# A change to a kernel

A Trainium2 kernel in raw Bass. Each change is traced through the code before it is run; then its result is given, and at the end why.

## The inputs

From the reference program:

~~~python
D_MODEL = 1024
BATCH = 1
SEQ = 256
DEPTH = 2
N_BRANCH = 4
BRANCH_W = 512
NORM_EPS = 1e-6
LRU_HEADS = 8
LRU_HD = BRANCH_W // LRU_HEADS
CONV_W = 4
LRU_C = 8.0
S5_GROUP = 16
S5_GROUPS = BRANCH_W // S5_GROUP
S5_STATE = 64
RET_HEADS = 4
RET_HD = BRANCH_W // RET_HEADS
RET_CHUNK = 128
RET_ROPE_BASE = 10000.0
NSA_HEADS = 8
NSA_KV_HEADS = 2
NSA_HD = BRANCH_W // NSA_HEADS
NSA_GQA = NSA_HEADS // NSA_KV_HEADS
CMP_LEN = 32
CMP_STRIDE = 16
CMP_HIDDEN = 256
SLC_BLOCK = 64
SLC_TOPK = 16
WIN = 512
Q_BLOCK = 128
ROPE_THETA = 500000.0
ROPE_DIM = NSA_HD // 4
FORCE_SCORE = 1e4
NEG = -1e30
NSA_KV_W = 6 * NSA_KV_HEADS * NSA_HD
IN_SIZES = (BRANCH_W, BRANCH_W, 3 * BRANCH_W, NSA_HEADS * NSA_HD, NSA_KV_W, 3 * NSA_HEADS,
            N_BRANCH * BRANCH_W, N_BRANCH * D_MODEL)
D_IN = sum(IN_SIZES)
kernel_name = 'hybrid_lru_s5_retention_nsa_block'
~~~

The reference program's inputs, by name, type and shape:

~~~text
x: float32 [1, 256, 1024]
norm_g: float32 [2, 1024]
w_in: float32 [2, 1024, 10008]
lru_conv_w: float32 [2, 4, 512]
lru_conv_b: float32 [2, 512]
lru_wa: float32 [2, 8, 64, 64]
lru_ba: float32 [2, 512]
lru_wx: float32 [2, 8, 64, 64]
lru_bx: float32 [2, 512]
lru_lambda: float32 [2, 512]
s5_lambda_re: float32 [2, 32, 64]
s5_lambda_im: float32 [2, 32, 64]
s5_b_re: float32 [2, 32, 64, 16]
s5_b_im: float32 [2, 32, 64, 16]
s5_c_re: float32 [2, 32, 16, 64]
s5_c_im: float32 [2, 32, 16, 64]
s5_log_dt: float32 [2, 32]
s5_d: float32 [2, 512]
s5_w_glu: float32 [2, 512, 1024]
s5_b_glu: float32 [2, 1024]
nsa_pos_k: float32 [2, 32, 64]
nsa_pos_v: float32 [2, 32, 64]
nsa_ck_w1: float32 [2, 2048, 256]
nsa_ck_w2: float32 [2, 256, 64]
nsa_cv_w1: float32 [2, 2048, 256]
nsa_cv_w2: float32 [2, 256, 64]
w_branch: float32 [2, 4, 512, 1024]
w_out: float32 [2, 1024, 1024]
final_norm_g: float32 [1024]
~~~

## The kernel

This version passes the check below. Parts that the changes do not touch are left out, as marked.

~~~python
import math
from contextlib import ExitStack
import numpy as np
import concourse.bass as bass
from concourse import mybir
P = 128
D = 1024
T = 256
TT = T // P
DEPTH = 2
BW = 512
KD = D // P
# ... lines 13 to 63 left out
V_NORM, V_CONV, V_CONVB, V_BA, V_BX, V_LAM, V_D, V_BGLU, V_LR, V_LI, V_DT, V_ROWS = (
    0, 8, 24, 28, 32, 36, 40, 44, 52, 68, 96, 112)
PER_LAYER = {
# ... lines 67 to 78 left out
    "rs_ready": 4, "rstd": 2, "rvar": 1, "sq": 4, "th_ready": 1, "th_sin": 3, "trig_done": 6, "u_ready": 1,
    "unit_used": 73, "v0_ready": 1, "v_ready": 2, "var": 2, "vbd_ready": 1, "vecT": 2, "vec_ready": 1,
    "vectors_loaded": 208, "vk_ready": 2, "vlo_done": 44, "wT_done": 4, "wT_ready": 4, "w_ready": 2,
    "wbd_ready": 2, "wl_loaded": 64, "xT_done": 4, "x_half": 3, "xc_ready": 1, "y_done": 2, "y_ready": 2,
# ... lines 83 to 100 left out
def shape_constants():
# ... lines 102 to 106 left out
    def rope(pos, base, rot):
        half = rot // 2
        inv = (f32(base) ** (-np.arange(half, dtype=f32) * f32(2.0) / f32(rot))).astype(f32)
# ... lines 110 to 135 left out
def hybrid_trunk(nc, a, out):
    f32, f32r = mybir.dt.float32, mybir.dt.float32r
    ALU, ACT, AX = mybir.AluOpType, mybir.ActivationFunctionType, mybir.AxisListType.X
    ctx = ExitStack()
    with ctx:
        def sb(name, shape, dt=f32):
            return ctx.enter_context(nc.sbuf_tensor(name, shape, dt))
        sems, sem_names = [], []
        def sem(name):
            sem_names.append(name)
            sems.append(ctx.enter_context(nc.semaphore(name)))
            return sems[-1]
        const = sb("const", [P, N_CONST])
        x = sb("x", [P, TT, D])
        raw = sb("raw", [P, N_RAW, 1024])
        w_hi = sb("w_hi", [P, N_SPLIT, 1024], f32r)
        w_lo = sb("w_lo", [P, N_SPLIT, 1024], f32r)
# ... lines 153 to 158 stand in the diff
        mt = sb("mt", [P, 2, TT, 512])
        gate = sb("gate", [P, 2, KB, T])
        rows = sb("rows", [P, P])
        rows2 = sb("rows2", [32, P])
        dt_in = sb("dt_in", [P, 2])
        vec = sb("vec", [P, V_ROWS])
        pos = sb("pos", [P, 2, 16])
        small = sb("small", [P, 30, 16])
        wa = sb("wa", [P, KB, P])
        wx = sb("wx", [P, KB, P])
        cw2 = sb("cw2", [P, 2, 2, HD])
        s5x = sb("s5x", [P, 4096])
        powers = sb("powers", [P, 2, LC, NS5])
        u_s5 = sb("u_s5", [P, KB, T])
# ... lines 173 to 182 left out
        st = sb("st", [P, 96])
# ... lines 184 to 220 left out
        merged_flat = merged[:, :, :].rearrange("p a n -> p (a n)")
# ... lines 222 to 259 left out
        g_row = kd[:, :, :, :, :, :].rearrange("p a y h u d -> p (a y h u d)")
        x_loaded, const_loaded = [sem("x_loaded0"), sem("x_loaded1")], sem("const_loaded")
        b_loaded, c_loaded, wl_loaded, cw1_loaded, cw_loaded = (sem(n) for n in (
            "b_loaded", "c_loaded", "wl_loaded", "cw1_loaded", "cw_loaded"))
        raw_loaded = [sem(f"raw_loaded{i}") for i in range(N_RAW)]
        hi_done, lo_done, vlo_done, unit_used = sem("hi_done"), sem("lo_done"), sem("vlo_done"), sem("unit_used")
        chunk_done = sem("chunk_done")
        evacuated = [sem("evacuated0"), sem("evacuated1")]
        dve_order = sem("dve_order")
        xT_done = sem("xT_done")
        hhi_done, hlo_done, hfull_done = sem("hhi_done"), sem("hlo_done"), sem("hfull_done")
        lam_abs, lam_exp, dt_exp, mag_arg, mag_exp = (sem(n) for n in ("lam_abs", "lam_exp", "dt_exp", "mag_arg", "mag_exp"))
        th_ready, th_sin = sem("th_ready"), sem("th_sin")
        w_ready, wbd_ready, wT_done, wT_ready = (sem(n) for n in ("w_ready", "wbd_ready", "wT_done", "wT_ready"))
        bb_ready, cT_done, v0_ready, v_ready, vk_ready, u_ready = (sem(n) for n in (
            "bb_ready", "cT_done", "v0_ready", "v_ready", "vk_ready", "u_ready"))
        ang_ready, trig_done, dec_ready, bu_done, bu_used, h_done = (sem(n) for n in (
            "ang_ready", "trig_done", "dec_ready", "bu_done", "bu_used", "h_done"))
        kp_done, kern_ready, y_done, y_ready = (sem(n) for n in ("kp_done", "kern_ready", "y_done", "y_ready"))
        z_arg, z_tanh, z_ready, z_hi, z_lo = (sem(n) for n in ("z_arg", "z_tanh", "z_ready", "z_hi", "z_lo"))
        cmp_read, cmpT_done, blk_ready = (sem(n) for n in ("cmp_read", "cmpT_done", "blk_ready"))
        hid_tm_ready, hidT_done, hid_arg, hid_tanh, hid_ready = (sem(n) for n in (
            "hid_tm_ready", "hidT_done", "hid_arg", "hid_tanh", "hid_ready"))
        gate_tanh, mt_free = (sem(n) for n in ("gate_tanh", "mt_free"))
        yg_ready, yg_hi, yg_lo = (sem(n) for n in ("yg_ready", "yg_hi", "yg_lo"))
        xc_ready, lru_mm, lru_act, lru_m2, lru_sqrt = (sem(n) for n in ("xc_ready", "lru_mm", "lru_act", "lru_m2", "lru_sqrt"))
        rope_ready, qkT_done, qkT_ready = sem("rope_ready"), sem("qkT_done"), sem("qkT_ready")
        rs_done, rs_ready, ro_done, rvar, rrstd, rn_ready, rnT_done, yr_ready = (sem(n) for n in (
            "rs_done", "rs_ready", "ro_done", "rvar", "rrstd", "rn_ready", "rnT_done", "yr_ready"))
        nrope_ready, nT_done, nT_ready = (sem(n) for n in (
            "nrope_ready", "nT_done", "nT_ready"))
        cw_done, kc_ready, vbd_ready, kcT_done, kcT_ready = (sem(n) for n in (
            "cw_done", "kc_ready", "vbd_ready", "kcT_done", "kcT_ready"))
        cs_done, cs_sub, cs_exp, cp_ready, cpT_done, cpT_ready, co_done, no_cmp = (sem(n) for n in (
            "cs_done", "cs_sub", "cs_exp", "cp_ready", "cpT_done", "cpT_ready", "co_done", "no_cmp"))
        at_even, at_s, at_max, at_exp, at_pT, at_pT_ready, at_o, at_no = (sem(n) for n in (
            "at_even", "at_s", "at_max", "at_exp", "at_pT", "at_pT_ready", "at_o", "at_no"))
        noT_done, nk_read, nq_read = sem("noT_done"), sem("nk_read"), sem("nq_read")
        mT_done, mhi_done, mlo_done = sem("mT_done"), sem("mhi_done"), sem("mlo_done")
        out_token, x_half = sem("out_token"), sem("x_half")
# ... lines 300 to 306 stand in the diff
                self.engine, self.l = engine, l
            def wait_ge(self, s, n):
                self.engine.wait_ge(s, n + self.l * per_layer[s.num])
        raw_target = []
        _count = [0] * N_RAW
        for u, (c, _, _, _) in enumerate(UNITS):
            _count[u % N_RAW] += 32 if c == CHUNK["cmp"] else 16
            raw_target.append(_count[u % N_RAW])
        def ch(name):
            return CHUNK[name] + 1
        def wait_unit_read(eng, u):
            c = UNITS[u][0]
            if u + 1 == UNIT_END[c]:
                eng.wait_ge(chunk_done, c + 1)
            else:
                eng.wait_ge(unit_used, UNIT_USED[u])
        def wait_slot_read(engine, l, s):
            if s >= N_SPLIT:
                wait_unit_read(Layer(engine, l), SPLIT_UNITS[s - N_SPLIT])
            elif l and UNITS[SPLIT_UNITS[s - N_SPLIT]][0] == CHUNK["out_1b"]:
                Layer(engine, l - 1).wait_ge(out_token, TT)
            elif l:
                wait_unit_read(Layer(engine, l - 1), SPLIT_UNITS[s - N_SPLIT])
# ... lines 330 to 340 left out
        def cw1(n):
            return merged[:, n, :] if n < 2 else mt[:, n - 2].rearrange("p a n -> p (a n)")
# ... lines 343 to 346 left out
        def bc(ap, shape):
            return ap.to_broadcast(shape)
        def load_unit(sp, u, l, signal):
# ... lines 350 to 357 left out
            half = 512 * int(name[4] if kind == "out" else name[-1]) if kind in ("merge", "branch", "out") else 0
# ... lines 359 to 371 left out
            elif kind == "merge":
                w_in(COL_MERGE + D * GATE_OF[name[6:-2]] + half, w)
# ... lines 374 to 376 left out
            elif kind == "branch":
                load(dst, a["w_branch"][l][GATE_OF[name[7:-2]]][k * P:(k + n) * P, half:half + w])
            else:
                load(dst, a["w_out"][l][k * P:(k + n) * P, half:half + w])
        def load_vectors(queue, l, names):
            def load(dst, src):
                queue.dma_start(dst, src).then_inc(vectors_loaded, 16)
# ... lines 384 to 406 left out
        def expand_dt(dve, l):
            Layer(dve, l).wait_ge(vectors_loaded, VECTORS_ALL)
            nc.vector.tensor_copy(rows[V_DT:V_ROWS, :].rearrange("p (g n) -> p g n", g=2),
                                  bc(dt_in[V_DT:V_ROWS, :].unsqueeze(2), [16, 2, 64])).then_inc(dt_rows, 1)
        def turn_vectors(pe, l):
            Layer(pe, l).wait_ge(dt_rows, 1)
# ... lines 413 to 415 left out
        def keep_vectors(dve, l):
            Layer(dve, l).wait_ge(vecT, 2)
# ... lines 418 to 420 left out
        def squares(half, t):
            e = slice(512 * half, 512 * half + 512)
            nc.scalar.activation(merged[:, t, e], x[:, t, e], ACT.Square,
                                 accum_out=st[:, 4 + 2 * half + t:5 + 2 * half + t]).then_inc(sq, 1)
        def mean_of_first_half(dve, l, link):
            Layer(dve, l).wait_ge(sq, TT if l else 2 * TT)
            link(nc.vector.tensor_scalar(st[:, 0:2], st[:, 4:6], 1.0 / D, EPS, ALU.mult, ALU.add))
        def mean_square(dve, l, t):
            Layer(dve, l).wait_ge(sq, TT + t + 1)
            nc.vector.scalar_tensor_tensor(st[:, t:t + 1], st[:, 6 + t:7 + t], 1.0 / D, st[:, t:t + 1],
                                           ALU.mult, ALU.add).then_inc(var, 1)
        def inverse_root(gp, l, t):
            Layer(gp, l).wait_ge(var, t + 1)
            nc.gpsimd.tensor_tensor(st[:, 2 + t:3 + t], st[:, t:t + 1], m_half[:, 0:1], ALU.pow).then_inc(rstd, 1)
        def scaled_identity(dve, l, t):
            Layer(dve, l).wait_ge(rstd, t + 1)
            nc.vector.tensor_scalar(diag[:, t, :], ident, st[:, 2 + t:3 + t], None, ALU.mult).then_inc(diag_done, 1)
        def turn_x(pe, l, t):
            Layer(pe, l).wait_ge(diag_done, t + 1)
# ... lines 440 to 445 left out
        with nc.Block() as block:
            for l in range(DEPTH):
                @block.sync
                def _(queue):
                    sp = Layer(queue, l)
                    def load_cw1(name):
                        for n in range(4):
                            queue.dma_start(cw1(n).rearrange("p (k n) -> p k n", k=4),
                                         a[f"nsa_{name}_w1"][l][512 * n:512 * n + 512, :].rearrange("(k p) n -> p k n", p=P)
                                         ).then_inc(cw1_loaded, 16)
                    def prefetch(u):
                        if l:
                            wait_low(Layer(queue, l - 1), NU - N_RAW + u)
                        load_unit(queue, u, l, raw_loaded[u])
                    if l == 0:
                        queue.dma_start(x[:, 0, :], a["x"][0][0:P, :]).then_inc(x_loaded[0], 16)
                        queue.dma_start(const[:, 0:P], a["constants"][:, 0:P]).then_inc(ident_loaded, 16)
                        queue.dma_start(x[:, 1, :], a["x"][0][P:T, :]).then_inc(x_loaded[1], 16)
                        sp.wait_ge(cleared, 1)
                        load_vectors(queue, 0, VECTORS_A)
                        prefetch(0)
                        prefetch(1)
                        queue.dma_start(const[:, P:N_CONST], a["constants"][:, P:N_CONST]).then_inc(const_loaded, 16)
# ... lines 469 to 471 left out
                    else:
                        for u in range(N_RAW):
                            prefetch(u)
                        Layer(queue, l - 1).wait_ge(mT_done, 2)
                    for f, name in enumerate(("s5_b_re", "s5_b_im")):
                        queue.dma_start(b_nat[:, f], a[name][l].rearrange("(s g) n c -> (g n) s c", g=2)).then_inc(b_loaded, 16)
                    for f, name in enumerate(("s5_c_re", "s5_c_im")):
                        for g in range(2):
                            queue.dma_start(c_nat[:, f, :, g], a[name][l].rearrange("(q r) c n -> (r c) q n", q=KB)).then_inc(c_loaded, 16)
                    cw1_at = {UNIT_END[CHUNK["ret_v"]] + 1: "ck", UNIT_END[CHUNK["gate_s5"]] + 2: "cv"}
                    for u in range(N_RAW, NU):
# ... lines 483 to 490 left out
                        if u == UNIT_END[CHUNK["nsa_kv"]]:
                            for tile, name in ((wa, "lru_wa"), (wx, "lru_wx")):
                                for g in range(2):
                                    queue.dma_start(tile[64 * g:64 * g + 64, :, 64 * g:64 * g + 64],
                                                 a[name][l].rearrange("(t g) i j -> g i t j", g=2)[g]).then_inc(wl_loaded, 16)
                            for m, name in enumerate(("nsa_ck_w2", "nsa_cv_w2")):
                                queue.dma_start(cw2[:, m], a[name][l].rearrange("(k p) d -> p k d", p=P)).then_inc(cw_loaded, 16)
                        if u == UNIT_END[CHUNK["merge_nsa_0"]]:
                            sp.wait_ge(nT_done, 2)
                            if l + 1 < DEPTH:
                                load_vectors(queue, l + 1, VECTORS_A + VECTORS_B)
                            else:
                                queue.dma_start(g_row, a["final_norm_g"].unsqueeze(0).to_broadcast([P, D])).then_inc(g_loaded, 16)
                        if u - N_RAW in SPLIT_UNITS:
                            wait_low(sp, u - N_RAW)
                        else:
# ... lines 507 to 517 stand in the diff
                    def zero_blocks(pool):
                        pool.memset(gate[:, :, :, :], 0.0)
                        pool.memset(cols(4096, 2560), 0.0).then_inc(blocks_zero, 1)
                    if l == 0:
                        pool.memset(diag[:, 0, :], 0.0)
                        pool.memset(rows[:], 0.0).then_inc(cleared, 1)
                        pool.memset(half_pi[:, :], math.pi / 2)
                        pool.memset(m_half[:, :], -0.5)
                        pool.memset(wa[:], 0.0)
                        pool.memset(wx[:], 0.0).then_inc(cleared, 1)
                        pool.wait_ge(cleared, 2)
                        pool.memset(s5_h[:, :, :, 0:1], 0.0).then_inc(cleared, 1)
                        zero_blocks(pool)
                        for t in range(TT):
                            inverse_root(pool, 0, t)
# ... lines 533 to 546 left out
                    nc.gpsimd.tensor_tensor(st[:, 88:96], st[:, 80:88], m_half[:, :], ALU.pow).then_inc(rrstd, 1)
                    split_lo(NU)
                    if l + 1 < DEPTH:
# ... lines 550 to 555 left out
                def _(scalar):
                    act = Layer(scalar, l)
                    done = [splits(UNIT_END[CHUNK["u_s5"]])]
                    def run(out_, in_, func, signal=None, **kw):
                        i = nc.scalar.activation(out_, in_, func, **kw)
                        if signal is not None:
                            i.then_inc(signal, 1)
                    def cast_units(upto):
                        for s in range(done[0], splits(upto)):
# ... lines 565 to 568 left out
                            run(w_hi[:, slot(s, l), 0:n * w], raw[:, u % N_RAW, 0:n * w], ACT.Copy, hi_done)
                        done[0] = max(done[0], splits(upto))
                    def cast_input(s, u):
                        Layer(scalar, s).wait_ge(raw_loaded[u], raw_target[u])
                        wait_slot_read(scalar, s, u)
                        run(w_hi[:, slot(u, s), :], raw[:, u, :], ACT.Copy, hi_done)
# ... lines 575 to 577 left out
                    def parameters(s):
                        stage = Layer(scalar, s)
                        stage.wait_ge(lam_abs, 1)
                        run(S(1)[:, 0:4], S(0)[:, 0:4], ACT.Exp, lam_exp, scale=-1.0)
# ... lines 582 to 588 left out
                        run(S(14), S(13), ACT.Sin, th_sin, bias=half_pi[:, 0:1], scale=-1.0)
                        run(S(15), S(12), ACT.Sin, th_sin)
                    if l == 0:
                        scalar.wait_ge(cleared, 1)
                        load_vectors(scalar, 0, VECTORS_B)
                        for t in range(TT):
                            scalar.wait_ge(x_loaded[t], 16)
                            for half in range(2):
                                squares(half, t)
# ... lines 598 to 603 left out
                    for k in range(KD):
                        if k % 2 == 0:
                            act.wait_ge(xT_done, k // 2 + 1)
                        run(h_hi[:, k, :], M[:, k // 2, (k % 2) * T:(k % 2 + 1) * T], ACT.Copy, hhi_done,
                            scale=vec[:, V_NORM + k:V_NORM + k + 1])
# ... lines 609 to 611 left out
                    for k in range(KD):
                        run(h_full[:, k, :], M[:, k // 2, (k % 2) * T:(k % 2 + 1) * T], ACT.Copy, hfull_done,
                            scale=vec[:, V_NORM + k:V_NORM + k + 1])
                    def trig(h):
# ... lines 616 to 619 left out
                        run(cos_sin[:, 1], ang_a, ACT.Sin, trig_done, scale=TURN)
                        act.wait_ge(trig_done, 3 * h + 2)
                        run(cos_sin[:, 0], ang_r, ACT.Sin, trig_done, scale=-TURN, bias=half_pi[:, 0:1])
                        run(ang_a[:, :, 1:NC5], bc(S(2)[:, HS * h:HS * h + HS].unsqueeze(2), [P, HS, NC5 - 1]), ACT.Copy)
                        run(ang_a[:, :, 0:1], S(2)[:, HS * h:HS * h + HS].unsqueeze(2), ACT.Copy, dec_ready, scale=0.0)
                    def spread_w(h):
# ... lines 626 to 630 left out
                        for g in range(2):
                            r = slice(64 * g, 64 * g + 64)
                            run(wbd[r, :, :, 0, g, :], bb[r, :, HS * h:HS * h + HS, :], ACT.Copy)
                            for f in range(2):
                                run(wbd[r, f, :, 1:LC, g, :], w_sum[h][f][r].rearrange("p (s e c) -> p s e c", s=HS, e=LC - 1),
                                    ACT.Copy, wbd_ready if f and g else None)
                    def keep_wT(h, f):
# ... lines 638 to 641 left out
                        run(wT[:, f].rearrange("p s n -> p (s n)"), MF[:, at:at + 1024], ACT.Copy, wT_ready)
                    def keep_v0():
                        act.wait_ge(cT_done, 1)
                        if l:
                            Layer(scalar, l - 1).wait_ge(x_half, 3)
                        for f in range(2):
                            for g in range(2):
                                r = slice(64 * g, 64 * g + 64)
                                run(v0[r, f].rearrange("p (b s) c -> p b s c", b=KB),
                                    M[r, f, :].rearrange("p (b s g c) -> p b s g c", b=KB, s=4, g=2)[:, :, :, g, :],
                                    ACT.Copy, v0_ready if f and g else None, scale=1.0 - 2.0 * f)
                    def spread_v(h):
# ... lines 654 to 656 left out
                        for g in range(2):
                            r = slice(64 * g, 64 * g + 64)
                            run(vk[r, :, :, 0, g, :], v0[r, :, HS * h:HS * h + HS, :], ACT.Copy)
                            for f in range(2):
                                run(vk[r, f, :, 1:LC + 1, g, :], v_sum[h][f][r].rearrange("p (s k c) -> p s k c", s=HS, k=LC),
                                    ACT.Copy, vk_ready if f and g else None)
                    def keep_u(e):
                        src = pr("u_s5")[:, :].rearrange("p (q c j) -> p q c j", q=KB, j=LC)[:, :, :, LC - 1 - e]
                        dst = uc.rearrange("p (q d) c -> p q d c", d=4)
                        for d in range(4):
                            run(dst[32 * e:32 * e + 32, :, d, :], src[32 * d:32 * d + 32], ACT.Copy,
                                u_ready if e == LC - 1 and d == 3 else None)
                    def keep_y(h):
                        act.wait_ge(y_done, h + 1)
                        run(y_s5[:, 2 * h:2 * h + 2, :].rearrange("p q (c i) -> p q c i", i=LC),
                            M[:, 1, :].rearrange("p (q i c) -> p q c i", q=2, i=LC), ACT.Copy, y_ready)
# ... lines 673 to 675 left out
                    run(u_s5[:, :, :].rearrange("p q (j c) -> p q j c", j=LC),
                        pr("u_s5")[:, :].rearrange("p (q c j) -> p q j c", q=KB, j=LC), ACT.Copy, evac("u_s5"))
# ... lines 678 to 682 left out
                    run(cmp_tm, cm[:, :, 0:256], ACT.Copy, cmp_read)
                    run(bgate[:, :, :], cm[:, :, 256:CMP_W], ACT.Tanh, cmp_read, scale=0.5)
# ... lines 685 to 687 left out
                    for h in range(NKV):
                        for s in range(2):
                            run(x2[64 * s:64 * s + 64, :, h, :],
                                pr("cmp")[64 * h:64 * h + 64, 0:512].rearrange("p (m t s) -> p m t s", m=2, s=2)[:, :, :, s],
                                ACT.Copy, evac("cmp") if h and s else None)
# ... lines 693 to 696 left out
                    run(u_lru[:, :, 3:T + 3], pr("u_lru")[:, :].rearrange("p (t n) -> p t n", t=KB), ACT.Copy, evac("u_lru"))
# ... lines 698 to 703 left out
                    run(flat(ret_v[:, :, :]), pr("ret_v")[:, :], ACT.Copy, evac("ret_v"))
# ... lines 705 to 709 left out
                    for t in range(TT):
                        for dup in range(2):
                            run(kd[:, t, :, :, dup, :], kv[:, t, :, 0], ACT.Copy)
                        run(nv[:, t].rearrange("p (y h) d -> p y h d", y=2), kv[:, t, :, 1], ACT.Copy,
# ... lines 714 to 716 left out
                    def hidden_rows(m, name):
                        act.wait_ge(chunk_done, ch(name))
                        run(hid_tm[:, m, :], pr(name)[:, 0:256], ACT.Copy, hid_tm_ready)
                    def hidden_turned(m, name):
                        act.wait_ge(hidT_done, m + 1)
                        run(hid_y[:, 64 * m:64 * m + 64], pr(name)[:, 512:576], ACT.Copy, evac(name))
# ... lines 723 to 725 left out
                    def gate_chunk(name):
# ... lines 727 to 732 left out
                        else:
                            run(flat(gate[:, i % 2]), pr("gate_" + name)[:, :], ACT.Tanh, gate_tanh, scale=0.5)
                    def merge_chunk(name, half):
                        i = BRANCHES.index(name)
                        full = f"merge_{name}_{half}"
                        next_cast(full)
                        if i == 1:
                            act.wait_ge(evac(f"branch_s5_{half}"), ev(f"branch_s5_{half}"))
                        if i > 1:
                            act.wait_ge(mt_free, 2 * (i - 2) + half + 1)
                        run(flat(mt[:, half]), pr(full)[:, :], ACT.Tanh, evac(full), scale=0.5)
                    def hi_of_gated(name):
# ... lines 745 to 751 left out
                        run(flat(ys_hi[:, :, :]), gated_features(name), ACT.Copy, yg_hi)
                    def attention_exp(i):
                        act.wait_ge(at_max, i + 1)
                        for b, g in enumerate((0, 2, 1, 3)):
                            run(prob[:, b * T:(b + 1) * T], prob[:, b * T:(b + 1) * T], ACT.Exp, at_exp,
                                bias=st[:, 40 + b:41 + b], accum_out=st[:, 52 + g:53 + g])
                            at = 1024 + b * P
                            run(prob[:, at:at + P], prob[:, at:at + P], ACT.Exp, at_exp,
                                bias=st[:, 44 + b:45 + b], accum_out=st[:, 48 + g:49 + g])
                    def attention_evac(i):
# ... lines 762 to 764 left out
                        run(flat(probT), MF[:, 0:1536], ACT.Copy, at_pT_ready)
# ... lines 766 to 772 left out
                    run(hid_q, hid_q, ACT.Tanh, hid_tanh, scale=GELU_C)
# ... lines 774 to 776 left out
                    run(gelu_t, gelu_t, ACT.Tanh, z_tanh, scale=GELU_C)
# ... lines 778 to 780 left out
                    run(flat(ys_hi[:, :, :]), flat(y_s5[:, :, :]), ACT.Copy, z_hi)
# ... lines 782 to 784 left out
                    run(flat(qT[:, :, :]), MF[:, 0:1024], ACT.Copy, qkT_ready)
                    next_cast("nsa_q")
                    run(nq, pr("nsa_q")[:, :], ACT.Copy, evac("nsa_q"), scale=HD ** -0.5)
                    cast_units(UNIT_END[CHUNK["nsa_q"]] + N_SPLIT)
                    act.wait_ge(lru_mm, 1)
                    for t in range(KB):
                        run(l_r[:, t, :], MF[:, t * T:(t + 1) * T], ACT.Tanh, lru_act, scale=0.5, bias=S(3)[:, t:t + 1])
                    for t in range(KB):
                        run(l_i[:, t, :], MF[:, 1024 + t * T:1024 + (t + 1) * T], ACT.Tanh, lru_act, scale=0.5,
# ... lines 794 to 796 left out
                    for t in range(KB):
                        run(l_a[:, t, :], l_r[:, t, :], ACT.Exp, lru_act, scale=S(4)[:, t:t + 1], bias=S(4)[:, t:t + 1])
                        run(l_m[:, t, :], l_r[:, t, :], ACT.Tanh, lru_act, scale=S(4)[:, 4 + t:5 + t], bias=S(4)[:, 4 + t:5 + t])
                    next_cast("glu_a")
                    act.wait_ge(qkT_done, 2)
                    run(flat(kT[:, :, :]), MF[:, 1024:2048], ACT.Copy, qkT_ready)
                    next_cast("glu_b")
                    act.wait_ge(lru_m2, 1)
                    for t in range(KB):
                        run(glu_t[:, t * T:(t + 1) * T], pr("glu_b")[:, t * T:(t + 1) * T], ACT.Tanh,
                            evac("glu_b") if t == KB - 1 else None, scale=0.5, bias=S(5)[:, t:t + 1])
                    act.wait_ge(nT_done, 1)
                    run(flat(nkT[:, :, :]), MF[:, 0:1024], ACT.Copy, nT_ready)
# ... lines 810 to 812 left out
                    run(flat(nqT[:, :, :]), MF[:, 1024:2048], ACT.Copy, nT_ready)
                    run(flat(l_m), flat(l_m), ACT.Sqrt, lru_sqrt, scale=0.25)
# ... lines 815 to 819 left out
                    run(kcT[:, :], M[:, 1, 0:32], ACT.Copy, kcT_ready)
# ... lines 821 to 824 left out
                    run(flat(qT[:, :, :]), MF[:, 1024:2048], ACT.Copy, yr_ready)
                    merge_chunk("lru", 1)
                    act.wait_ge(cpT_done, 1)
                    run(cmp_pT, M[:, 3, 0:256], ACT.Copy, cpT_ready)
# ... lines 829 to 847 left out
                    gate_chunk("nsa")
                    cast_room("gate_nsa", 1)
                    attention_evac(3)
                    merge_chunk("nsa", 0)
                    cast_room("merge_nsa_0", 1)
                    hi_of_gated("nsa")
                    merge_chunk("nsa", 1)
                    cast_room("branch_nsa_0")
                    for half in range(2):
                        act.wait_ge(mT_done, half + 1)
                        run(flat(h_hi[:, 4 * half:4 * half + 4, :]), MF[:, 1024 * half:1024 * half + 1024], ACT.Copy, mhi_done)
                        if not half:
                            cast_units(UNIT_END[CHUNK["branch_nsa_1"]] + N_SPLIT)
                    cast_units(NU)
                    if l + 1 < DEPTH:
# ... lines 863 to 872 stand in the diff
                def _(vector):
                    dve = Layer(vector, l)
                    v = nc.vector
                    def link(i):
                        links[0] += 1
                        i.then_inc(dve_order, 1)
                        vector.wait_ge(dve_order, links[0])
                    lam, lam_i, lam_r = vec[:, V_LAM:V_LAM + 4], vec[:, V_LI:V_LI + 16], vec[:, V_LR:V_LR + 16]
                    def parameters_a(s):
                        stage = Layer(vector, s)
                        stage.wait_ge(vec_ready, 1)
                        v.scalar_tensor_tensor(S(0)[:, 0:4], lam, -1.0, lam, ALU.mult, ALU.max).then_inc(lam_abs, 1)
                        v.tensor_scalar(S(3)[:, 0:8], vec[:, V_BA:V_BA + 8], 0.5, None, ALU.mult)
                        v.tensor_scalar(S(5)[:, 0:4], vec[:, V_BGLU + 4:V_BGLU + 8], 0.5, None, ALU.mult)
                        v.tensor_scalar(S(11), lam_r, -1e-4, None, ALU.min)
                        stage.wait_ge(dt_exp, 1)
                        link(v.tensor_tensor(S(19), lam_i, S(8), ALU.mult))
# ... lines 890 to 895 left out
                    def parameters_b(s):
                        stage = Layer(vector, s)
# ... lines 898 to 902 left out
                    def parameters_c(s):
                        stage = Layer(vector, s)
# ... lines 905 to 937 left out
                    def input_lo(s, u):
                        Layer(vector, s).wait_ge(hi_done, u + 1)
# ... lines 940 to 961 left out
                    for k in range(0, KD, 2):
                        dve.wait_ge(hhi_done, k + 2)
                        dve.wait_ge(hfull_done, k + 2)
                        v.tensor_tensor(flat(h_lo[:, k:k + 2, :]), flat(h_full[:, k:k + 2, :]),
# ... lines 966 to 972 left out
                    def make_w(h):
                        e = slice(HS * h, HS * h + HS)
                        shape = [P, HS, LC - 1, 16]
                        b0, b1 = (bc(bb[:, f, e, :].unsqueeze(2), shape) for f in range(2))
                        p0, p1 = (bc(powers[:, f, 0:LC - 1, e].rearrange("p k s -> p s k").unsqueeze(3), shape) for f in range(2))
# ... lines 978 to 981 left out
                    def make_v(h):
                        e = slice(HS * h, HS * h + HS)
                        shape = [P, HS, LC, 16]
                        c0, c1 = (bc(v0[:, f, e, :].unsqueeze(2), shape) for f in range(2))
                        p0, p1 = (bc(powers[:, f, :, e].rearrange("p k s -> p s k").unsqueeze(3), shape) for f in range(2))
# ... lines 987 to 992 left out
                    def angles(h):
# ... lines 994 to 997 left out
                        tm = bc(cst("time").rearrange("p (c j) -> p c j", j=LC)[:, :, 0].unsqueeze(1), shape)
                        hi, lo = (bc(S(i)[:, HS * h:HS * h + HS].unsqueeze(2), shape) for i in (16, 17))
# ... lines 1000 to 1026 left out
                    def scan_out(h):
# ... lines 1028 to 1033 left out
                        n = slice(0, NC5 - 1)
# ... lines 1035 to 1042 left out
                    f_re = bc(S(24).unsqueeze(2), [P, NS5, 16])
                    f_im = bc(S(25).unsqueeze(2), [P, NS5, 16])
# ... lines 1045 to 1086 left out
                    def branch(name, half):
                        i = BRANCHES.index(name)
                        full = f"branch_{name}_{half}"
                        dst, m = merged[:, half, :], flat(mt[:, half])
# ... lines 1091 to 1099 left out
                    def rotate(src, dst, at, read):
                        shape = [P, TT, NHQ, 8]
                        cos, sin = (bc(cst(f"nsa_{f}{at}").rearrange("p (a c) -> p a c", a=TT).unsqueeze(2), shape) for f in ("cos", "sin"))
# ... lines 1103 to 1146 left out
                    for m in range(2):
                        for r8 in range(2):
                            src = x2[:, m].rearrange("p h (n r) -> p r h n", r=8)[:, :, :, r8:r8 + NCMP]
                            at = 16 * m + 8 * r8
                            i = v.tensor_tensor(blocks[:, at:at + 8, :, 0:NCMP], src,
                                                bc(pos[:, m, 8 * r8:8 * r8 + 8].unsqueeze(2).unsqueeze(3), [P, 8, 2, NCMP]), ALU.add)
# ... lines 1153 to 1183 left out
                    for k in range(2):
                        i = v.tensor_copy(hid8[:, k].rearrange("p (h g) n -> p h g n", h=NKV),
                                          bc(hid[:, 1, k].rearrange("p (h n) -> p h n", h=NKV).unsqueeze(2), [P, NKV, 4, 16]))
                    i.then_inc(hid_ready, 1)
                    def rope_ret(n, name):
                        ro4 = merged[:, n].rearrange("p (a h c) -> p a h c", a=TT, h=NH_RET)
                        src = pr(name)[:, :].rearrange("p (a h c) -> p a h c", a=TT, h=NH_RET)
                        shape = [P, TT, NH_RET, 64]
                        cos = bc(cst("ret_cos").rearrange("p (a c) -> p a c", a=TT).unsqueeze(2), shape)
                        sin = bc(cst("ret_sin").rearrange("p (a c) -> p a c", a=TT).unsqueeze(2), shape)
                        lo, hi = slice(0, 64), slice(64, 128)
# ... lines 1195 to 1270 left out
                    v.tensor_scalar(st[:, 80:88], mv[:, :, 1], EPS_RET, None, ALU.add).then_inc(rvar, 1)
# ... lines 1272 to 1274 left out
                    v.tensor_copy(kc[:, :, :], bc(kps.unsqueeze(1), [32, 2, HD]))
# ... lines 1276 to 1279 left out
                    v.tensor_tensor(kc[:, :, 0:8], bc(kc_t[:, 0].unsqueeze(1), [32, 2, 8]), bc(kc_t[:, 1].unsqueeze(1), [32, 2, 8]), ALU.subtract)
                    v.tensor_tensor(kc[:, :, 8:16], bc(kc_t[:, 2].unsqueeze(1), [32, 2, 8]), bc(kc_t[:, 3].unsqueeze(1), [32, 2, 8]), ALU.add).then_inc(kc_ready, 1)
                    v.tensor_tensor(vbd[:, :, :], bc(M[:, 0, HD:2 * HD].unsqueeze(1), [P, NHQ, HD]),
                                    bc(cst("head").unsqueeze(2), [P, NHQ, HD]), ALU.mult).then_inc(vbd_ready, 1)
                    dve.wait_ge(rrstd, 1)
                    for n in range(TT * NH_RET):
                        i = v.tensor_scalar(ro[:, n * P:(n + 1) * P], o_ret[:, n, :], mv[:, n, 0:1], st[:, 88 + n:89 + n],
# ... lines 1287 to 1292 left out
                    add = bc(cst("cmp_add").rearrange("p (a n) -> p a n", a=TT).unsqueeze(2), shape)
                    keep = bc(cst("cmp_keep").rearrange("p (a n) -> p a n", a=TT).unsqueeze(2), shape)
# ... lines 1295 to 1298 left out
                    link(v.tensor_reduce(st[:, 8:24], cs2, AX, ALU.max))
                    v.tensor_tensor(cs2, cs2, bc(st[:, 8:24].unsqueeze(2), [P, 16, 16]), ALU.subtract).then_inc(cs_sub, 1)
# ... lines 1301 to 1304 left out
                    link(v.tensor_reduce(st[:, 24:40], cs2, AX, ALU.add))
                    link(v.tensor_scalar(st[:, 24:40], st[:, 24:40], 1e-30, None, ALU.max))
                    link(v.reciprocal(st[:, 24:40], st[:, 24:40]))
                    coef = st[:, 24:40].rearrange("p (e a h) -> p e a h", e=2, a=TT)
# ... lines 1309 to 1311 left out
                    for e_ in range(2):
                        i = v.tensor_tensor(cp[:, e_], cmp_s[:, e_], bc(coef[:, e_].unsqueeze(3), shape), ALU.mult)
                    i.then_inc(cp_ready, 1)
                    def attention_max(i):
# ... lines 1316 to 1319 left out
                        v.tensor_tensor(prob[:, 0:1024].rearrange("p (b n) -> p b n", b=4),
                                        MF[:, 0:1024].rearrange("p (b n) -> p b n", b=4),
                                        bc(causal.unsqueeze(1), [P, 4, T]), ALU.add)
                        link(v.tensor_tensor(prob[:, 1024:1536].rearrange("p (b n) -> p b n", b=4),
                                             M[:, 2, :].rearrange("p (b n) -> p b n", b=4),
                                             bc(causal[:, P:T].unsqueeze(1), [P, 4, P]), ALU.add))
                        v.tensor_reduce(st[:, 40:44], prob[:, 0:1024].rearrange("p (b n) -> p b n", b=4), AX, ALU.max, negate=True)
                        v.tensor_reduce(st[:, 44:48], prob[:, 1024:1536].rearrange("p (b n) -> p b n", b=4), AX, ALU.max,
                                        negate=True).then_inc(at_max, 1)
                    def attention_out(i):
                        y, h = i // NKV, i % NKV
                        dve.wait_ge(at_exp, 8 * (i + 1))
                        link(v.reciprocal(st[:, 56:64], st[:, 48:56]))
                        cf = st[:, 64:72].rearrange("p (a g) -> p a g", a=TT)
                        link(v.tensor_tensor(cf, st[:, 56:64].rearrange("p (a g) -> p a g", a=TT),
# ... lines 1335 to 1337 left out
                        cfb = bc(cf.unsqueeze(3), [P, TT, 4, HD])
# ... lines 1339 to 1367 left out
                    if l + 1 < DEPTH:
                        expand_dt(vector, l + 1)
                    for half in range(2):
                        if half:
                            branch("nsa", 1)
                        dve.wait_ge(mhi_done, half + 1)
                        v.tensor_tensor(flat(h_lo[:, 4 * half:4 * half + 4, :]), MF[:, 1024 * half:1024 * half + 1024],
                                        flat(h_hi[:, 4 * half:4 * half + 4, :]).bitcast(f32), ALU.subtract).then_inc(mlo_done, 1)
                    if l + 1 < DEPTH:
                        split_lo("out_0b", 0)
                        keep_vectors(vector, l + 1)
                        split_lo("out_0b", 1)
                        parameters_a(l + 1)
                    else:
                        split_lo("out_0b", 0, 1)
                    split_lo("out_1b", 0, 1)
# ... lines 1384 to 1407 stand in the diff
                    if l + 1 < DEPTH:
                        scaled_identity(vector, l + 1, 0)
# ... lines 1410 to 1420 stand in the diff
                    mm = nc.tensor.matmul
                    def tr(dst, src, rows_=P):
                        return nc.tensor.transpose(dst, src, ident[0:rows_, 0:rows_])
                    def split_product(dst, left, right, start, stop):
                        for n, (i, j) in enumerate(((0, 0), (0, 1), (1, 0))):
                            last = mm(dst, left[i], right[j], start=start and n == 0, stop=stop and n == 2, skip_group_check=True)
                        return last
                    def chunk(name, part=2):
                        c = CHUNK[name]
                        _, kt, w = CHUNKS[c]
                        u0 = UNIT_END[c - 1] if c else 0
                        n_units = UNIT_END[c] - u0
                        kind = name.split("_")[0]
                        todo = part if isinstance(part, range) else {
                            0: range(n_units // 2), 1: range(n_units // 2, n_units), 2: range(n_units)}[part]
# ... lines 1436 to 1438 left out
                        for n in todo:
# ... lines 1440 to 1446 left out
                            for kk in range(nk):
# ... lines 1448 to 1453 left out
                                if name in NATIVE:
                                    rw = raw[:, u % N_RAW, kk * w:(kk + 1) * w]
                                    if name == "u_lru":
                                        for m in range(4):
                                            last = mm(ps[:, m * T:(m + 1) * T], rw[:, m * P:(m + 1) * P], h_full[:, k, :],
                                                      start=st_ and m % 2 == 0, stop=sp_, skip_group_check=True)
                                    else:
                                        for t in range(TT):
                                            last = mm(ps[:, 512 * t:512 * t + w], h_full[:, k, t * P:(t + 1) * P], rw,
# ... lines 1463 to 1477 left out
                    def input_chunk():
                        ps = pr("u_s5")
                        for k in range(KD):
# ... lines 1481 to 1483 left out
                            for m in range(4):
                                e = slice((k % 2) * 512 + m * P, (k % 2) * 512 + (m + 1) * P)
# ... lines 1486 to 1488 left out
                        for k in range(KD):
                            pe.wait_ge(hlo_done, 2 * (k // 2) + 2)
                            for m in range(4):
                                e = slice((k % 2) * 512 + m * P, (k % 2) * 512 + (m + 1) * P)
# ... lines 1493 to 1578 left out
                    def own_outputs(h):
# ... lines 1580 to 1582 left out
                        for q in range(2):
                            for k in range(LC):
                                for d in range(4):
                                    u = u_s5[32 * d:32 * d + 32, 2 * h + q, :].rearrange("p (j c) -> p j c", j=LC)
                                    mm(outputs(q, slice(k, LC), d), kern[32 * d:32 * d + 32, h, q, k, :], u[:, 0:LC - k, :],
# ... lines 1588 to 1645 left out
                    blocks_T(0, merged[:, 0]).then_inc(qkT_done, 1)
# ... lines 1647 to 1658 left out
                    blocks_T(1024, merged[:, 1]).then_inc(qkT_done, 1)
# ... lines 1660 to 1672 left out
                    def ret_out(h):
                        pe.wait_ge(rs_ready, h + 1)
                        e = slice(h * P, (h + 1) * P)
# ... lines 1676 to 1703 left out
                    def compressed_scores():
                        for t in range(TT):
                            for h in range(4):
                                at = t * 64 + h * 16
                                for e in range(2):
                                    r = slice(64 * e, 64 * e + 64)
# ... lines 1710 to 1725 left out
                    def attention_scores(i):
# ... lines 1727 to 1729 left out
                        def early(e, n):
                            r, at = slice(64 * e, 64 * e + 64), (2 * e + n) * P
                            return mm(M[:, 2, at:at + P], nqT[r, 2 * h + n, 0:P], nkT[r, i, 0:P], start=True, stop=True)
                        def late(e, n):
                            r = slice(64 * e, 64 * e + 64)
# ... lines 1735 to 1749 left out
                    def attention_product(i):
# ... lines 1751 to 1753 left out
                        for b, g in enumerate((0, 2, 1, 3)):
                            for at, block, key, first, final in ((0, 8 + b, 0, True, True), (256, 2 * b, 0, True, False),
                                                                 (256, 2 * b + 1, 1, False, True)):
                                for j in range(0, P, 32):
                                    last = mm(M[j:j + 32, 3, at + g * HD:at + (g + 1) * HD], probT[:, block, j:j + 32], nv[:, key, i, :],
                                              start=first, stop=final)
# ... lines 1760 to 1799 left out
                    blocks_T(0, merged[:, 0]).then_inc(mT_done, 1)
# ... lines 1801 to 1804 left out
                    blocks_T(1024, merged[:, 1]).then_inc(mT_done, 1)
                    if l + 1 < DEPTH:
# ... lines 1807 to 1811 left out
                    if l + 1 < DEPTH:
                        Layer(tensor, l + 1).wait_ge(vec_ready, 1)
# ... lines 1814 to 1819 left out
def kernel(**inputs):
# ... lines 1821 to 1829 left out
    result = nc.dram_tensor("out", (1, T, D), _mybir.dt.float32, kind="ExternalOutput").ap()
    hybrid_trunk(nc, aps, result)
    r = _run(nc, [{f"in_{n}": v for n, v in arrays.items()}], core_ids=[0])
    return r.results[0]["out"]
~~~

## The check

Each version is built for the chip and then run in the instruction-level simulator with its race detector on. The run must end, and the outputs must be finite and agree with the reference within bounds. A version can fail by a data race, a semaphore race, a deadlock, NaN or inf, wrong values, a read of memory that it has not written, or a refusal by the build. The simulator fills memory that was never written with NaN and refuses most reads of bytes that still belong to an earlier tile.

## Change 1, to the kernel above

~~~diff
--- before.py
+++ after.py
@@ -153,6 +153,7 @@
         h_hi = sb("h_hi", [P, KD, T], f32r)
         h_lo = sb("h_lo", [P, KD, T], f32r)
         h_full = sb("h_full", [P, KD, T])
+        result = h_full[:, :, :].rearrange("p k t -> p (k t)").rearrange("p (a n) -> p a n", a=TT)
         ys_hi = sb("ys_hi", [P, KB, T], f32r)
         ys_lo = sb("ys_lo", [P, KB, T], f32r)
         merged = sb("merged", [P, TT, D])
@@ -300,7 +301,8 @@
         ident_loaded, cleared, blocks_zero = sem("ident_loaded"), sem("cleared"), sem("blocks_zero")
         vectors_loaded, dt_rows, vecT, vec_ready = (sem(n) for n in ("vectors_loaded", "dt_rows", "vecT", "vec_ready"))
         sq, var, rstd, diag_done = (sem(n) for n in ("sq", "var", "rstd", "diag_done"))
-        g_loaded, normed, stored = (sem(n) for n in ("g_loaded", "normed", "stored"))
+        g_loaded, gained, normed, stored = (sem(n) for n in ("g_loaded", "gained", "normed", "stored"))
+        normed_act, stored_act = sem("normed_act"), sem("stored_act")
         per_layer = {t.num: PER_LAYER.get(n, 0) for n, t in zip(sem_names, sems)}
         class Layer:
             def __init__(self, engine, l):
@@ -507,11 +509,14 @@
                             wait_unit_read(sp, u - N_RAW)
                         load_unit(queue, u, l, raw_loaded[u % N_RAW])
                     if l + 1 == DEPTH:
-                        for n in range(2 * TT):
-                            queue.wait_ge(normed, n + 1)
-                            t, e = n // 2, slice(512 * (n % 2), 512 * (n % 2) + 512)
-                            queue.dma_start(out[0, t * P:(t + 1) * P, e], merged[:, t, e]).then_inc(stored, 16)
-                        queue.wait_ge(stored, 32 * TT)
+                        for half in range(2):
+                            queue.wait_ge(normed_act, half + 1)
+                            e = slice(512 * half, 512 * half + 512)
+                            queue.dma_start(out[0, 0:P, e], result[:, 0, e]).then_inc(stored, 16)
+                        queue.wait_ge(normed, 1)
+                        queue.dma_start(out[0, P:T, 512:1024], result[:, 1, 512:1024]).then_inc(stored, 16)
+                        queue.wait_ge(stored, 48)
+                        queue.wait_ge(stored_act, 16)
                 @block.gpsimd
                 def _(pool):
                     gp = Layer(pool, l)
@@ -863,10 +868,22 @@
                         parameters(l + 1)
                         cast_input(l + 1, 0)
                         cast_input(l + 1, 1)
+                    def normalize(t, half, ready):
+                        e = slice(512 * half, 512 * half + 512)
+                        Layer(scalar, DEPTH).wait_ge(rstd, t + 1)
+                        scalar.wait_ge(gained, ready)
+                        run(result[:, t, e], result[:, t, e], ACT.Copy, normed_act, scale=st[:, 2 + t:3 + t])
                     for half in range(2):
                         for t in range(TT):
                             act.wait_ge(x_half, 1 + half * (t + 1))
                             squares(half, t)
+                            if l + 1 == DEPTH and (half, t) == (1, 0):
+                                normalize(0, 0, 1)
+                    if l + 1 == DEPTH:
+                        normalize(0, 1, 2)
+                        normalize(1, 0, 1)
+                        scalar.wait_ge(normed_act, 3)
+                        scalar.dma_start(out[0, P:T, 0:512], result[:, 1, 0:512]).then_inc(stored_act, 16)
                         if l + 1 < DEPTH:
                             cast_input(l + 1, 2 + half)
                 @block.vector
@@ -1384,24 +1401,27 @@
                     if l + 1 < DEPTH:
                         input_lo(l + 1, 0)
                         input_lo(l + 1, 1)
-                    def final(t, half):
-                        e = slice(512 * half, 512 * half + 512)
-                        if t == 0 and half == 0:
-                            vector.wait_ge(g_loaded, 16)
-                        Layer(vector, DEPTH).wait_ge(rstd, t + 1)
-                        v.scalar_tensor_tensor(merged[:, t, e], x[:, t, e], st[:, 2 + t:3 + t], g_row[:, e],
-                                               ALU.mult, ALU.mult).then_inc(normed, 1)
+                    def gain_second_half(t):
+                        dve.wait_ge(x_half, t + 2)
+                        v.tensor_tensor(result[:, t, 512:1024], x[:, t, 512:1024], g_row[:, 512:1024], ALU.mult).then_inc(gained, 1)
                     dve.wait_ge(chunk_done, ch("out_0b"))
                     dst = x[:, :, 0:512]
                     v.scalar_tensor_tensor(dst, pr("out_0b")[:, :].rearrange("p (a n) -> p a n", a=TT), 0.25, dst,
                                            ALU.mult, ALU.add).then_inc(x_half, 1)
                     if l + 1 < DEPTH:
                         parameters_b(l + 1)
+                    else:
+                        vector.wait_ge(g_loaded, 16)
+                        dve.wait_ge(x_half, 1)
+                        v.tensor_tensor(result[:, :, 0:512], x[:, :, 0:512], bc(g_row[:, 0:512].unsqueeze(1), [P, TT, 512]),
+                                        ALU.mult).then_inc(gained, 1)
                     for t in range(TT):
                         dve.wait_ge(out_token, t + 1)
                         dst = x[:, t, 512:1024]
                         v.scalar_tensor_tensor(dst, pr("out_1b")[:, 512 * t:512 * t + 512], 0.25, dst,
                                                ALU.mult, ALU.add).then_inc(x_half, 1)
+                        if l + 1 == DEPTH:
+                            gain_second_half(t)
                         if t == 0:
                             mean_of_first_half(vector, l + 1, link)
                             mean_square(vector, l + 1, 0)
@@ -1410,11 +1430,10 @@
                         mean_square(vector, l + 1, 1)
                         scaled_identity(vector, l + 1, 1)
                     else:
-                        final(0, 0)
                         mean_square(vector, l + 1, 1)
-                        final(0, 1)
-                        final(1, 0)
-                        final(1, 1)
+                        Layer(vector, DEPTH).wait_ge(rstd, 2)
+                        vector.wait_ge(gained, 3)
+                        v.tensor_scalar(result[:, 1, 512:1024], result[:, 1, 512:1024], st[:, 3:4], None, ALU.mult).then_inc(normed, 1)
                 @block.tensor
                 def _(tensor):
                     pe = Layer(tensor, l)
~~~

### Trace

1. The diff, hunk by hunk.
 - Buffers: `result` is a new view of `h_full`, shape [P, 2, 1024].
 - Semaphores: `gained`, `normed_act` and `stored_act` are added.
 - Sync: the four final stores become three, reading `result` and waiting on `normed_act` and `normed`; then `stored` 48 and `stored_act` 16.
 - Scalar: `normalize` is added, with one call inside the squares loop, and a new `if l + 1 == DEPTH:` block after it with two more calls and a DMA. The context lines with `cast_input(l + 1, 2 + half)` follow that block.
 - Vector: `final` goes; `gain_second_half`, a gain product over the first half, and a last `tensor_scalar` come in.

2. The alias. `h_full` is [P, 8, 256], so 2048 floats per partition, and `result` splits them as 2 by 1024. The sizes agree. Could PE still be reading `h_full`? The native matmuls read it, and the printed reader is inside `chunk`. The first write to `result` follows `dve.wait_ge(chunk_done, ch("out_0b"))` on DVE, and `out_0b` comes after the chunks that take the normalized input. The Trainium skill's TensorE page says matmuls start and complete in program order, so those reads are finished. This holds for the last layer, the only one that writes `result`.

3. Store counts. Sync issues two DMAs for row block 0 and one for row block 1's second half, so `stored` reaches 3 × 16 = 48. Scalar issues the fourth, so `stored_act` reaches 16. Together the column and row ranges cover all of `out`. `normed` is now incremented once and awaited at 1.

4. The gain and scale chain in the last layer. DVE increments `gained` to 1 after the first-half product, to 2 in `gain_second_half(0)`, and to 3 in `gain_second_half(1)`. On ACT, `normalize(0, 0, 1)` needs 1, `normalize(0, 1, 2)` needs 2, and `normalize(1, 0, 1)` needs 1. All increments come from one FIFO engine. Could `normalize(0, ...)` block on `rstd` because ACT itself must still supply a square? For t=0, `mean_square` waits `sq >= TT + 1`, and ACT has issued `squares(1, 0)` before the call. For t=1, `squares(1, 1)` comes after `normalize(0, 0, 1)` but does not depend on it in reverse. No cycle appears there.

5. DVE's last instruction waits for `rstd` 2 and `gained` 3, then scales `result[:, 1, 512:1024]` by `st[:, 3:4]`, the slot that `inverse_root(…, 1)` writes. The gain products read `x` after `x_half` 1 and after `x_half` t+2, the values their own producers bring. The operands are SBUF fp32 and all start at partition 0. ACT takes a [P, 1] scale, which its page allows.

6. The scalar hunk's indentation. Before the change, the text was a loop `for half in range(2):` with an inner `for t in range(TT):`, followed at the inner loop's column by `if l + 1 < DEPTH:` and `cast_input(l + 1, 2 + half)`. That `if` belonged to the outer loop body, so in layer 0 it ran with half = 0 and 1, casting units 2 and 3 of layer 1. After the change, the new `if l + 1 == DEPTH:` stands at the column of `for half`, which ends the loop. The old `if l + 1 < DEPTH:` is at the deeper column, so to which block does it now belong? It is the next statement of the new block's body, at the same column as `normalize(0, 1, 2)` and `scalar.dma_start(...)`.

7. Running it. For l = 0: `l + 1 == DEPTH` is 1 == 2, false, so the block is skipped together with the nested `if`. For l = 1: 2 == 2 is true, the normalizations run, and the nested test 2 < 2 is false. So `cast_input(1, 2)` and `cast_input(1, 3)` are never issued. Python accepts this layout without an error.

8. What those casts supply. `cast_input` copies `raw[:, u, :]` into `w_hi[:, slot(u, s), :]` with an increment of `hi_done`. `input_chunk` has 8 k blocks, and `(k % 2) * 512` puts two in a 1024-wide unit, so it needs units 0 to 3. `cast_units` starts at `done = [splits(UNIT_END[CHUNK["u_s5"]])]`, beyond those units, so it does not replace them. The printed calls left for layer 1 are `cast_input(l + 1, 0)` and `cast_input(l + 1, 1)`. Layer 0's own casts fall in lines left out, which the passing version shares; had those covered layer 1 too, units 2 and 3 would have been cast twice there.

9. The waits. `input_lo(s, u)` does `Layer(vector, s).wait_ge(hi_done, u + 1)`. For layer 1 and u = 2 that is the per-layer total plus 3. ACT has supplied the total plus 2. Could a later ACT cast raise it? The next printed consumer on ACT is the evacuation of `pr("u_s5")`, which requires the finished `input_chunk`; that chunk requires units 2 and 3 and their low parts. If no cast is issued ahead of that evacuation, ACT waits for PE, PE for DVE's low parts, and DVE for `hi_done`: a closed circle. Lines 609-611 and 673-675 are left out, and a `cast_units` there could lift the count early, with unit 2's slot holding old data.

10. Even then layer 1's `hi_done` ends two short of its per-layer total, so waits numbered for its last two split units can never be met by any increment. A premature wait would additionally let DVE read slots that ACT has not written for layer 1. That outcome depends on unseen casts; the shortage itself does not.

11. Weighing. The store and gain work traces through. The certain fault is the loss of two casts at the layer boundary, leaving `hi_done` short on every schedule. The forecast is a hang early in layer 1, around the first input chunk; a race or stale weights would come first only if unseen casts lift the count.

Verdict before the run: it deadlocks (chance of passing: 3 in 100).

### Result

The version deadlocked.

~~~text
DeadlockException: Deadlock detected!
simulate(): machine quiescent with 17 timeline(s) still parked — deadlock:
  core 0 I-4485: parked on SemWait { wait: SyncWait { sync_type: semaphore, id: 114, ant_name: Some("vlo_done"), wait_mode: sem_ge_imm, wait_value: Some(47), wait_reg: None }, receive_overhead_ns: 0 }
  core 0 I-4720: parked on SemWait { wait: SyncWait { sync_type: semaphore, id: 112, ant_name: Some("hi_done"), wait_mode: sem_ge_imm, wait_value: Some(141), wait_reg: None }, receive_overhead_ns: 8 }
  core 0 I-4917: parked on SemWait { wait: SyncWait { sync_type: semaphore, id: 116, ant_name: Some("chunk_done"), wait_mode: sem_ge_imm, wait_value: Some(36), wait_reg: None }, receive_overhead_ns: 8 }
[cut]
~~~

## Trying a fix

Steps 6 to 9 found it. `vlo_done` 47 is the printed 44 per layer plus 3, layer 1's third low part. `hi_done` 141 is likely a total of 100 plus 41, a wait for a later cast than unit 2's. `chunk_done` 36 likely awaits that layer's first chunk.

~~~diff
--- before.py
+++ after.py
@@ -880,4 +880,6 @@
                             if l + 1 == DEPTH and (half, t) == (1, 0):
                                 normalize(0, 0, 1)
+                        if l + 1 < DEPTH:
+                            cast_input(l + 1, 2 + half)
                     if l + 1 == DEPTH:
                         normalize(0, 1, 2)
@@ -885,6 +887,4 @@
                         scalar.wait_ge(normed_act, 3)
                         scalar.dma_start(out[0, P:T, 0:512], result[:, 1, 0:512]).then_inc(stored_act, 16)
-                        if l + 1 < DEPTH:
-                            cast_input(l + 1, 2 + half)
                 @block.vector
                 def _(vector):
~~~

Layer 0 again casts units 2 and 3 for layer 1, after the squares of each half as in the passing version, so `hi_done` regains both increments. The new last-layer code stays whole. Its `gained`, `rstd`, `normed_act` and store counts close without a cycle. The remaining risk is a fault that the deadlock hid: a left-out alias or late use of `h_full`, or an ordering on `result` that the race detector rejects. Chance of passing: 88 in 100.

The patched version passed the check.

The run confirms that issuing both casts inside `for half` lets the program end with agreeing outputs, and that no second fault was hidden behind the deadlock; the patched version was not run on a chip. The patch cures the fault and gives up no part of the change. Reading `hi_done` 141 as 100 plus 41, and `chunk_done` 36 as layer 1's first chunk, rests on left-out lines, as the try's "likely" says.

## Why change 1 failed

The deciding rule is from the code: a wait needs increments that some instruction issues, and in Python a statement belongs to the block that its column and the lines above it give. Before the change `for half in range(2):` was the nearest line above the two lines at a shallower column, so they stood in its body and layer 0 issued both casts. No page is needed to see that on a chip the count would fall short too and the run would hang; not run.

The trace in hindsight. The trace's forecast was right for the right cause. Steps 6 and 7 decided it, by reading the indentation and running both values of `l`; step 9 carried the missing casts to `hi_done`. Step 1 is wrong in one phrase: the `cast_input` context lines do not follow the new block but stand inside it, as step 6 finds. Step 9's doubt, that left-out lines 609-611 and 673-675 might lift the count early, did not come true: the run parked early in layer 1. Step 10's premature wait depended on that doubt and did not come first; the patched version issues both casts. Step 8's remark on double casting rested on left-out lines. The store, alias and gain parts in steps 2 to 5 drew no message, and the patched version keeps them and passes.

To carry over. When a block is inserted at a shallower column just before existing lines, re-read which loop or condition those lines now belong to, and run each condition for every value of the layer index, counting the semaphore increments lost.
